# A change to a kernel

A Trainium2 kernel in Tile for eight cores. Each change is traced through the code before it is run; then its result is given, and at the end why.

## The inputs

From the reference program:

~~~python
D_MODEL = 2048
BATCH = 1
SEQ = 256
DEPTH = 1
EPS = 1e-6
SSM_D_INNER = 2 * D_MODEL
SSM_HEAD_DIM = 64
SSM_N_HEADS = SSM_D_INNER // SSM_HEAD_DIM
SSM_N_GROUPS = 8
SSM_HEADS_PER_GROUP = SSM_N_HEADS // SSM_N_GROUPS
SSM_D_STATE = 128
SSM_CONV = 4
SSM_CHUNK = 128
SSM_CONV_DIM = SSM_D_INNER + 2 * SSM_N_GROUPS * SSM_D_STATE
SSM_PROJ = SSM_D_INNER + SSM_CONV_DIM + SSM_N_HEADS
GDN_N_HEADS = 16
GDN_HEAD_K = 128
GDN_HEAD_V = 256
GDN_KEY_DIM = GDN_N_HEADS * GDN_HEAD_K
GDN_VAL_DIM = GDN_N_HEADS * GDN_HEAD_V
GDN_CONV = 4
GDN_CHUNK = 64
GDN_CONV_DIM = 2 * GDN_KEY_DIM + GDN_VAL_DIM
GDN_PROJ = GDN_CONV_DIM + GDN_VAL_DIM + 2 * GDN_N_HEADS
N_BRANCHES = 2
GATE_PROJ = N_BRANCHES * D_MODEL
IN_PROJ = SSM_PROJ + GDN_PROJ + GATE_PROJ
PEER_HEADS = 8
PEER_N_KEYS = 128
PEER_N_EXPERTS = PEER_N_KEYS * PEER_N_KEYS
PEER_D_KEY = 256
PEER_HALF = PEER_D_KEY // 2
PEER_TOPK = 16
PEER_TOKEN_BLOCK = 128
kernel_name = "hybrid_ssd_gdn_peer_block"
~~~

The reference program's inputs, by name, type and shape, before any split over the cores:

~~~text
x: bfloat16 [1, 256, 2048]
mix_norm_w: bfloat16 [1, 2048]
w_in: bfloat16 [1, 2048, 26720]
gate_b: bfloat16 [1, 2, 2048]
ssm_conv_w: bfloat16 [1, 4, 6144]
ssm_conv_b: bfloat16 [1, 6144]
ssm_dt_bias: bfloat16 [1, 64]
ssm_a_log: bfloat16 [1, 64]
ssm_d: bfloat16 [1, 64]
ssm_norm_w: bfloat16 [1, 4096]
gdn_conv_w: bfloat16 [1, 4, 8192]
gdn_dt_bias: bfloat16 [1, 16]
gdn_a_log: bfloat16 [1, 16]
gdn_norm_w: bfloat16 [1, 256]
w_branch_ssm: bfloat16 [1, 4096, 2048]
w_branch_gdn: bfloat16 [1, 4096, 2048]
w_out: bfloat16 [1, 2048, 2048]
ffn_norm_w: bfloat16 [1, 2048]
peer_w_q: bfloat16 [1, 2048, 2048]
peer_sub_keys: bfloat16 [1, 8, 2, 128, 128]
peer_u: bfloat16 [1, 16384, 2048]
peer_v: bfloat16 [1, 16384, 2048]
final_norm_w: bfloat16 [2048]
~~~

## The kernel

This version passes the check below. Parts that the changes do not touch are left out, as marked.

~~~python
from concourse import mybir
import concourse.bass as bass
from concourse.masks import make_identity
from concourse.kernels.custom_comms.mesh import (
    tile_mesh_allgather_device,
    tile_mesh_alltoall_device,
)
ACT = mybir.ActivationFunctionType
ALU = mybir.AluOpType
AX = mybir.AxisListType
F32 = mybir.dt.float32
BF16 = mybir.dt.bfloat16
I32 = mybir.dt.int32
U32 = mybir.dt.uint32
GRP = [list(range(8))]
EPS = 1e-6
GB = 10304
def input_shard_spec():
    c8 = ("core_a", "core_b", "hbm")
    return {
        "w_branch_ssm": (None, None, c8),
        "w_branch_gdn": (None, None, c8),
# ... lines 23 to 35 left out
DBG = None
def kernel(tc, ins, outs):
    nc = tc.nc
    V, S, G, T, SY = nc.vector, nc.scalar, nc.gpsimd, nc.tensor, nc.sync
    out = outs[0]
    pid = nc.partition_id()
    pid_s = pid
    def dump(name, ap, shape, dt=F32):
        if DBG is not None:
            d = nc.dram_tensor("dbg_" + name, list(shape), dt)
            G.dma_start(out=d[tuple(slice(None) for _ in shape)], in_=ap)
            DBG.append("dbg_" + name)
    from contextlib import ExitStack
    with ExitStack() as es:
        cst = es.enter_context(tc.tile_pool(name="cst", bufs=1))
        wp = es.enter_context(tc.tile_pool(name="wp", bufs=1))
        ur = es.enter_context(tc.tile_pool(name="ur", bufs=2))
        mid_es = ExitStack()
        mid = mid_es.enter_context(tc.tile_pool(name="mid", bufs=1))
        wk = mid_es.enter_context(tc.tile_pool(name="wk", bufs=2))
        ps = es.enter_context(tc.psum_pool(name="ps", bufs=3))
        ps2 = es.enter_context(tc.psum_pool(name="ps2", bufs=2))
        def rsqrt(x, shape):
            a = wk.tile(list(shape), F32, name="rq_a", tag="rqa", bufs=4)
            b = wk.tile(list(shape), F32, name="rq_b", tag="rqb", bufs=4)
            ai = a[:].bitcast(I32)
            V.tensor_scalar(ai, x.bitcast(I32), 1, None, ALU.logical_shift_right)
            V.tensor_scalar(ai, ai, -1.0, float(0x5F3759DF), ALU.mult, ALU.add)
            for it in range(2):
                V.scalar_tensor_tensor(b[:], a[:], -0.5, a[:], ALU.mult, ALU.mult)
                V.tensor_tensor(b[:], b[:], x, ALU.mult)
                V.scalar_tensor_tensor(x if it == 1 else a[:], b[:], 1.5, a[:], ALU.add, ALU.mult)
        def acc():
            return ps.tile([128, 512], F32, name="acc", tag="acc")
        def ch():
            return ps.tile([128, 512], F32, name="ch", tag="ch")
        def tpb(dt=BF16):
            return ps2.tile([128, 8, 128], dt, name="tpb", tag="tpb")
        def W16(name, slot):
            return wp.tile([128, 8192], BF16, name=name, tag=f"s{slot}")
        xst = W16("xst", 6)
        xs = xst[:, 0:4096].rearrange("p (a b) -> p a b", a=2)
        xn = xst[:, 4096:8192].rearrange("p (a b) -> p a b", a=2)
        xv = ins["x"][0].rearrange("(tt p) d -> p tt d", p=128)
        for tt in range(2):
            SY.dma_start(out=xs[:, tt, :], in_=xv[:, tt, :])
        cw = ur.tile([4, 2048], BF16, name="cw", tag="u")
        gcw = ins["gdn_conv_w"][0]
        scw = ins["ssm_conv_w"][0]
        scb = ins["ssm_conv_b"]
        mwr = wk.tile([32, 128], BF16, name="mwr", bufs=1)
        S.dma_start(out=mwr[0:16, :], in_=ins["mix_norm_w"][0].rearrange("(a b) -> a b", a=16))
        for (src, base, w, o) in ((gcw, 0, 256, 0), (gcw, 2048, 256, 256), (gcw, 4096, 512, 512),
                                  (scw, 0, 512, 1024), (scw, 4096, 128, 1536), (scw, 5120, 128, 1664)):
            S.dma_start(out=cw[0:4, o:o + w], in_=src[:, bass.ds(pid_s * w + base, w)])
        win = ins["w_in"][0].rearrange("(ko p) n -> p ko n", p=128)
        wsm = cst.tile([128, 16, 12], BF16, name="wsm")
        SY.dma_start(out=wsm[:, :, 0:8], in_=win[:, :, bass.ds(pid * 8 + 10240, 8)])
        SY.dma_start(out=wsm[:, :, 8:10], in_=win[:, :, bass.ds(pid * 2 + GB + 12304, 2)])
        SY.dma_start(out=wsm[:, :, 10:12], in_=win[:, :, bass.ds(pid * 2 + GB + 12288, 2)])
        sb12 = cst.tile([128, 12], BF16, name="sb12")
        V.memset(sb12[:], 0.0)
        al10 = cst.tile([128, 10], BF16, name="al10")
        SY.dma_start(out=sb12[:, 0:8], in_=ins["ssm_dt_bias"][0].partition_broadcast(128))
        SY.dma_start(out=sb12[:, 8:10], in_=ins["gdn_dt_bias"][0].partition_broadcast(128))
        SY.dma_start(out=al10[:, 0:8], in_=ins["ssm_a_log"][0].partition_broadcast(128))
        SY.dma_start(out=al10[:, 8:10], in_=ins["gdn_a_log"][0].partition_broadcast(128))
        def load_w(cols, t):
            n = sum(w for _, _, w in cols)
            tv = t[:, 0:16 * n].rearrange("p (ko n) -> p ko n", ko=16)
            o = 0
            for base, mul, w in cols:
                for kh in range(2):
                    SY.dma_start(out=tv[:, kh * 8:kh * 8 + 8, o:o + w],
                                 in_=win[:, kh * 8:kh * 8 + 8, bass.ds(pid * mul + base, w)])
                o += w
            return tv
        w_qk = load_w([(GB, 256, 256), (GB + 2048, 256, 256)], W16("w_qk", 0))
        brow = mid.tile([1, 768], BF16, name="brow")
        for (base, w, o) in ((0, 512, 0), (4096, 128, 512), (5120, 128, 640)):
            G.dma_start(out=brow[0:1, o:o + w], in_=scb[:, bass.ds(pid * w + base, w)])
        gnw = cst.tile([128, 256], BF16, name="gnw")
        SY.dma_start(out=gnw[:], in_=ins["gdn_norm_w"][0].partition_broadcast(128))
        itm = ur.tile([128, 1024], I32, name="itm", tag="u")
        iv = itm[:].rearrange("p (a b) -> p a b", a=8)
        skr = iv[:, 7, :].bitcast(BF16).rearrange("p (a b) -> p a b", a=2)
        SY.dma_start(out=skr, in_=ins["peer_sub_keys"][0, 0].rearrange("p k d -> k p d"))
        gbr = cw[0:2, 1792:2048]
        SY.dma_start(out=gbr, in_=ins["gate_b"][0])
        w_x = load_w([(4096, 512, 512)], W16("w_x", 2))
        bct = W16("bct", 3)
        w_bc = load_w([(8192, 128, 128), (9216, 128, 128)], bct)
        w_v = load_w([(GB + 4096, 512, 512)], W16("w_v", 1))
        dsk = cst.tile([128, 8], BF16, name="dsk")
        SY.dma_start(out=dsk[:], in_=ins["ssm_d"][0].partition_broadcast(128))
        snw = cst.tile([128, 512], BF16, name="snw")
        SY.dma_start(out=snw[:], in_=ins["ssm_norm_w"][0].partition_broadcast(128))
        w_zs = load_w([(0, 512, 512)], W16("w_zs", 4))
        w_zg = load_w([(GB + 8192, 512, 512)], W16("w_zg", 5))
        w_gt = load_w([(22624, 256, 256), (24672, 256, 256)], W16("w_gt", 6))
        ident = cst.tile([128, 128], BF16, name="ident")
        make_identity(nc, ident[:])
        onesf = cst.tile([128, 128], F32, name="onesf")
        V.memset(onesf[:], 1.0)
        onesb = cst.tile([1, 256], BF16, name="onesb")
        V.memset(onesb[:], 1.0)
        tri = cst.tile([128, 128], F32, name="tri")
        G.affine_select(tri[:], onesf[:], pattern=[[1, 128]], compare_op=ALU.is_ge, fill=0.0, base=0, channel_multiplier=-1)
        maskU = cst.tile([128, 128], BF16, name="maskU")
        V.memset(maskU[:], 0.0)
        G.affine_select(maskU[:], maskU[:], pattern=[[1, 128]], compare_op=ALU.is_ge, fill=-30000.0, base=0, channel_multiplier=-1)
        ii, jj, xr = iv[:, 0, :], iv[:, 1, :], iv[:, 2, :]
        G.iota(ii, pattern=[[1, 128]], base=0, channel_multiplier=0)
        G.iota(jj, pattern=[[0, 128]], base=0, channel_multiplier=1)
        iob = cst.tile([128, 128], BF16, name="iob")
        V.tensor_copy(iob[:], ii)
        iof16 = cst.tile([128, 16], F32, name="iof16")
        V.tensor_copy(iof16[:], ii[:, 0:16])
        mixT = cst.tile([128, 16], F32, name="mixT")
        pt = tpb()
        T.transpose(pt[:, 0, 0:16], mwr[0:16, :], ident[0:16, 0:16])
        V.tensor_copy(mixT[:], pt[:, 0, 0:16])
        xnT = bct[:, 4096:8192].rearrange("p (a b) -> p a b", a=16)
        ss = cst.tile([128, 2], F32, name="ss")
        ss2 = cst.tile([128, 2, 2], F32, name="ss2")
        for tt in range(2):
            S.activation(xn[:, tt, 0:1024], xs[:, tt, 0:1024], ACT.Square, accum_out=ss2[:, tt, 0:1])
            V.scalar_tensor_tensor(xn[:, tt, 1024:2048], xs[:, tt, 1024:2048], 1.0, xs[:, tt, 1024:2048], ALU.mult, ALU.mult, accum_out=ss2[:, tt, 1:2])
            V.tensor_tensor(ss[:, tt:tt + 1], ss2[:, tt, 0:1], ss2[:, tt, 1:2], ALU.add)
            V.tensor_scalar(ss[:, tt:tt + 1], ss[:, tt:tt + 1], 1.0 / 2048, EPS, ALU.mult, ALU.add)
            rsqrt(ss[:, tt:tt + 1], [128, 1])
            V.tensor_scalar(xn[:, tt, :], xs[:, tt, :], ss[:, tt:tt + 1], None, ALU.mult)
            for hf in range(2):
                pt = tpb()
                for k in range(8):
                    ko = hf * 8 + k
                    T.transpose(pt[:, k, :], xn[:, tt, ko * 128:(ko + 1) * 128], ident[:])
                if hf == 0 or tt == 0:
                    V.tensor_tensor(xnT[:, hf * 8:hf * 8 + 8, tt * 128:(tt + 1) * 128], pt[:],
                                    mixT[:, hf * 8:hf * 8 + 8].unsqueeze(2).to_broadcast([128, 8, 128]), ALU.mult)
                else:
                    for k in range(8):
                        ko = hf * 8 + k
                        S.mul(xnT[:, ko, tt * 128:(tt + 1) * 128], pt[:, k, :], mixT[:, ko:ko + 1])
        negA = cst.tile([128, 10], F32, name="negA")
        S.activation(negA[:], al10[:], ACT.Exp)
        V.tensor_scalar(negA[:], negA[:], -1.0, None, ALU.mult)
        pss = ch()
        for tt in range(2):
            for ko in range(16):
                T.matmul(pss[:, tt * 12:tt * 12 + 12], xnT[:, ko, tt * 128:(tt + 1) * 128], wsm[:, ko, :], start=ko == 0, stop=ko == 15)
        sm = cst.tile([128, 2, 12], F32, name="sm")
        V.tensor_tensor(sm[:], pss[:, 0:24].rearrange("p (a b) -> p a b", a=2), sb12[:].unsqueeze(1).to_broadcast([128, 2, 12]), ALU.add)
        sp = cst.tile([128, 2, 10], F32, name="sp")
        S.activation(sp[:], sm[:, :, 0:10], ACT.Softplus)
        beta = cst.tile([128, 2, 2], F32, name="beta")
        S.activation(beta[:], sm[:, :, 10:12], ACT.Tanh, scale=0.5)
        V.tensor_scalar(beta[:], beta[:], 0.5, 0.5, ALU.mult, ALU.add)
        dta = cst.tile([128, 2, 10], F32, name="dta")
        V.tensor_tensor(dta[:], sp[:], negA[:].unsqueeze(1).to_broadcast([128, 2, 10]), ALU.mult)
        pcs = ch()
        for tt in range(2):
            T.matmul(pcs[:, tt * 20:tt * 20 + 10], tri[:], dta[:, tt, :], start=True, stop=True)
            T.matmul(pcs[:, tt * 20 + 10:tt * 20 + 20], onesf[:], dta[:, tt, :], start=True, stop=True)
        cs = cst.tile([128, 2, 20], F32, name="cs")
        V.tensor_copy(cs[:], pcs[:, 0:40].rearrange("p (a b) -> p a b", a=2))
        ecs = cst.tile([128, 2, 10], F32, name="ecs")
        S.activation(ecs[:], cs[:, :, 0:10], ACT.Exp)
        tend = cst.tile([128, 2, 10], F32, name="tend")
        V.tensor_tensor(tend[:], cs[:, :, 10:20], cs[:, :, 0:10], ALU.subtract)
        S.activation(tend[:], tend[:], ACT.Exp)
        def decay(tt, h0, n, d):
            R = ch()
            Rv = R[:, 0:n * 128].rearrange("p (a b) -> p a b", a=n)
            T.matmul(Rv, ident[:], maskU[:].unsqueeze(1).to_broadcast([128, n, 128]), start=True, stop=False)
            for i in range(n):
                T.matmul(Rv[:, i, :], dta[:, tt, h0 + i:h0 + i + 1].to_broadcast([128, 128]), tri[:], start=False, stop=i == n - 1)
            df = wk.tile([128, 4, 128], F32, name="df", tag="f2k", bufs=2)
            V.tensor_tensor(df[:, 0:n, :], Rv, cs[:, tt, h0:h0 + n].unsqueeze(2).to_broadcast([128, n, 128]), ALU.subtract)
            S.activation(d, df[:, 0:n, :], ACT.Exp)
        dec = mid.tile([128, 2, 10, 128], BF16, name="dec")
        for tt in range(2):
            decay(tt, 8, 2, dec[:, tt, 8:10, :])
        cwT = cst.tile([128, 14, 4], F32, name="cwT")
        dgt = W16("diag", 7)
        diag = dgt[:, 0:14 * 4 * 128].rearrange("p (j k c) -> p j k c", j=14, k=4)
        pt = tpb()
        for j in range(14):
            T.transpose(pt[:, 0, j * 4:j * 4 + 4], cw[:, j * 128:(j + 1) * 128], ident[0:4, 0:4])
        V.tensor_copy(cwT[:], pt[:, 0, 0:56].rearrange("p (j k) -> p j k", j=14))
        for j in range(14):
            for k in range(4):
                (V if j < 8 else G).tensor_scalar(diag[:, j, k, :], ident[:], cwT[:, j, k:k + 1], None, ALU.mult)
        Mk = mid.tile([128, 7, 128], BF16, name="Mk")
        V.tensor_tensor(xr, ii, jj, ALU.bitwise_xor)
        for k in range(7):
            sh = iv[:, 3 + k % 4, :]
            V.tensor_scalar(sh, xr, k, None, ALU.logical_shift_right)
            V.tensor_scalar(Mk[:, k, :], sh, 1, None, ALU.is_equal)
        gb = cst.tile([128, 2, 2], F32, name="gb")
        pt = tpb()
        for ct in range(2):
            T.transpose(pt[:, ct, 0:2], gbr[:, ct * 128:(ct + 1) * 128], ident[0:2, 0:2])
            V.tensor_scalar(gb[:, :, ct], pt[:, ct, 0:2], 0.5, None, ALU.mult)
        skT = cst.tile([128, 2, 128], F32, name="skT")
        pt = tpb()
        for p in range(2):
            T.transpose(pt[:, p, :], skr[:, p, :], ident[:])
        V.tensor_copy(skT[:], pt[:, 0:2, :])
        pT = mid.tile([128, 14, 260], BF16, name="pT")
        G.memset(pT[:, :, 0:3], 0.0)
        ev = [0]
        def evac(o, i):
            ev[0] += 1
            if ev[0] % 2:
                V.tensor_copy(o, i)
            else:
                S.copy(o, i)
        def projT(w, wo, j):
            a = acc()
            for ko in range(16):
                T.matmul(a[:, 0:256], w[:, ko, wo:wo + 128], xnT[:, ko, :], start=ko == 0, stop=ko == 15)
            evac(pT[:, j, 3:259], a[:, 0:256])
        def projN(w, tt):
            a = acc()
            for ko in range(16):
                T.matmul(a[:], xnT[:, ko, tt * 128:(tt + 1) * 128], w[:, ko, :], start=ko == 0, stop=ko == 15)
            return a
        def convN(js, tt, dst, bias):
            a = acc()
            for n, j in enumerate(js):
                sl = a[:, n * 128:(n + 1) * 128]
                for k in range(4):
                    T.matmul(sl, pT[:, j, tt * 128 + k:tt * 128 + k + 128], diag[:, j, k, :], start=k == 0, stop=(k == 3 and not bias))
                if bias:
                    T.matmul(sl, onesb[0:1, 0:128], brow[0:1, (j - 8) * 128:(j - 7) * 128], start=False, stop=True)
            S.activation(dst, a[:, 0:len(js) * 128], ACT.Silu)
        def convT(j, dst):
            a = acc()
            for k in range(4):
                T.matmul(a[:, 0:256], diag[:, j, k, :], pT[:, j, k:k + 256], start=k == 0, stop=False)
            T.matmul(a[:, 0:256], brow[0:1, (j - 8) * 128:(j - 7) * 128], onesb[0:1, :], start=False, stop=True)
            S.activation(dst, a[:, 0:256], ACT.Silu)
        qk = mid.tile([128, 2, 512], BF16, name="qk")
        vv = mid.tile([128, 2, 512], BF16, name="vv")
        xx = mid.tile([128, 2, 512], BF16, name="xx")
        Bn = mid.tile([128, 128], BF16, name="Bn")
        BT = mid.tile([128, 256], BF16, name="BT")
        CT = mid.tile([128, 256], BF16, name="CT")
        for j in range(4):
            projT(w_qk, j * 128, j)
        for tt in range(2):
            for h0 in (0, 4):
                decay(tt, h0, 4, dec[:, tt, h0:h0 + 4, :])
        for tt in range(2):
            convN([0, 1, 2, 3], tt, qk[:, tt, :], False)
        LT = mid.tile([128, 4, 128], BF16, name="LT")
        AT = mid.tile([128, 4, 128], BF16, name="AT")
        kdec = mid.tile([128, 2, 128], BF16, name="kdec")
        gq = mid.tile([128, 2, 2, 128], BF16, name="gq")
        rqk = cst.tile([128, 2, 4], F32, name="rqk")
        rkb = cst.tile([128, 2, 2], F32, name="rkb")
        rkbg = cst.tile([128, 2, 2], F32, name="rkbg")
        rqg = cst.tile([128, 2, 2], F32, name="rqg")
        rke = cst.tile([128, 2, 2], F32, name="rke")
        for tt in range(2):
            sq = wk.tile([128, 512], F32, name="sq", tag="f2k", bufs=2)
# ... lines 303 to 313 left out
            for h in range(2):
                q_ = qk[:, tt, h * 128:(h + 1) * 128]
                k_ = qk[:, tt, 256 + h * 128:256 + (h + 1) * 128]
                nn = wk.tile([128, 5, 128], BF16, name="nn")
# ... lines 318 to 330 left out
                nT = wk.tile([128, 3, 128], BF16, name="nT")
# ... lines 332 to 340 left out
        for tt in range(2):
            L2 = LT[:, tt * 2:tt * 2 + 2, :]
            X = wk.tile([128, 2, 128], BF16, name=f"X{tt}")
            XT = wk.tile([128, 2, 128], BF16, name=f"XT{tt}")
            for k in range(7):
                ck = wk.tile([128, 2, 128], BF16, name=f"ck{tt}", bufs=2)
# ... lines 347 to 357 left out
                P1 = wk.tile([128, 2, 128], BF16, name=f"P1{tt}", tag=f"P1{tt}", bufs=2)
# ... lines 359 to 364 left out
                if k < 6:
                    for i in range(2):
                        T.matmul(z3[:, i, :], XT[:, i, :], P1[:, i, :], start=True, stop=True)
                    Xn = wk.tile([128, 2, 128], BF16, name=f"X{tt}")
                    V.tensor_tensor(Xn[:], X[:], z3, ALU.add)
                XTn = wk.tile([128, 2, 128], BF16, name=f"XT{tt}")
                V.tensor_tensor(XTn[:], XT[:], z2, ALU.add)
                XT = XTn
                if k < 6:
                    X = Xn
            XTs.append(XT)
        yT = cst.tile([128, 2, 2, 4, 128], BF16, name="yT")
# ... lines 377 to 380 left out
        def finish_y(y, br, tt):
            pt = tpb()
            for j in range(4):
                T.transpose(pt[:, j, :], y[:, j * 128:(j + 1) * 128], ident[:])
            V.tensor_copy(yT[:, br, tt, :, :], pt[:, 0:4, :])
            tile_mesh_allgather_device(tc, yflat[br][:, tt], yT[:, br, tt, :, :].rearrange("p a b -> p (a b)"),
                                       "R p f -> S p R f", replica_groups=GRP)
# ... lines 388 to 394 left out
        for tt in range(2):
            convN([8, 9, 10, 11], tt, xx[:, tt, :], True)
        h0 = mid.tile([128, 512], BF16, name="h0")
        ysum = []
        for tt in range(2):
            pcb = ch()
            T.matmul(pcb[:, 0:128], BT[:, tt * 128:(tt + 1) * 128], CT[:, tt * 128:(tt + 1) * 128], start=True, stop=True)
            cb = wk.tile([128, 128], BF16, name="cb")
            V.tensor_copy(cb[:], pcb[:, 0:128])
            x3 = xx[:, tt, :].rearrange("p (a b) -> p a b", a=8)
            xdt = wk.tile([128, 8, 64], BF16, name="xdt", tag="b1k", bufs=4)
            V.tensor_tensor(xdt[:], x3, sp[:, tt, 0:8].unsqueeze(2).to_broadcast([128, 8, 64]), ALU.mult)
            py = ch()
            for q in range(2):
                sc = wk.tile([128, 4, 128], BF16, name="sc", tag="b1k", bufs=4)
# ... lines 410 to 413 left out
            y1 = wk.tile([128, 512], F32, name="y1", tag="y1", bufs=2)
            V.tensor_tensor(y1[:].rearrange("p (a b) -> p a b", a=8), x3, dsk[:].unsqueeze(2).to_broadcast([128, 8, 64]), ALU.mult)
            V.tensor_tensor(y1[:], y1[:], py[:], ALU.add)
            if tt == 0:
                xde = wk.tile([128, 8, 64], BF16, name="xde", tag="b1k", bufs=4)
# ... lines 419 to 422 left out
            else:
                p_f = ch()
                T.matmul(p_f[:], CT[:, 128:256], h0[:], start=True, stop=True)
                yo = wk.tile([128, 512], F32, name="sq", tag="f2k", bufs=2)
# ... lines 427 to 433 left out
        for tt in range(2):
# ... lines 435 to 437 left out
        vn = mid.tile([128, 2, 512], BF16, name="vn")
        S1 = mid.tile([128, 2, 256], BF16, name="S1")
        osum = pT[:].rearrange("p a b -> p (a b)")[:, 0:2048].bitcast(F32).rearrange("p (a b) -> p a b", a=2)
        for tt in range(2):
            rhs = vb[:, 0, :]
            if tt == 1:
# ... lines 444 to 446 left out
                r = wk.tile([128, 512], BF16, name="r", tag="b1k", bufs=4)
# ... lines 448 to 464 left out
            oss = wk.tile([128, 2], F32, name="oss")
            for h in range(2):
                jk = wk.tile([128, 512], BF16, name="jk", tag="b1k", bufs=4)
# ... lines 468 to 472 left out
        for tt in range(2):
            a = projN(w_zs, tt)
            wz = wk.tile([128, 512], BF16, name="wz", tag="b1k", bufs=4)
# ... lines 476 to 478 left out
            oss = wk.tile([128, 2], F32, name="oss")
            jk = wk.tile([128, 512], BF16, name="jk", tag="b1k", bufs=4)
# ... lines 481 to 483 left out
            y = wk.tile([128, 512], BF16, name="y", tag="b1k", bufs=4)
            V.scalar_tensor_tensor(y[:], y1[:], oss[:, 0:1], snw[:], ALU.mult, ALU.mult)
            finish_y(y, 0, tt)
        for tt in range(2):
            a = projN(w_zg, tt)
            wz = wk.tile([128, 512], BF16, name="wz", tag="b1k", bufs=4)
            S.activation(wz[:], a[:], ACT.Silu)
            y = wk.tile([128, 512], BF16, name="y", tag="b1k", bufs=4)
# ... lines 492 to 495 left out
        def stage_ur(i):
            t = ur.tile([128, 2048], BF16, name="u", tag="u")
            SY.dma_start(out=t[:], in_=uv[i])
            urow[i] = t[:]
        def stage4(i0, slot):
            tv = W16(f"ust{i0}", slot)[:].rearrange("p (a d) -> p a d", a=4)
            for k in range(4):
                SY.dma_start(out=tv[:, k, :], in_=uv[i0 + k])
                urow[i0 + k] = tv[:, k, :]
        def load_b(nm, slot):
            tv = W16(nm, slot)[:].rearrange("p (k n) -> p k n", k=32)
            src = ins[nm][0].rearrange("(k p) n -> p k n", p=128)
            for q in range(2):
                SY.dma_start(out=tv[:, q * 16:q * 16 + 16, :], in_=src[:, q * 16:q * 16 + 16, :])
            return tv
# ... lines 511 to 516 left out
        xres = cst.tile([128, 512], BF16, name="xres")
        wff = cst.tile([128, 512], BF16, name="wff")
        fwB = cst.tile([128, 512], BF16, name="fwB")
# ... lines 520 to 526 left out
        selz = cst.tile([128, 240], BF16, name="selz")
        V.memset(selz[:], 0.0)
        m32 = cst.tile([128, 128], F32, name="m32")
        with nc.allow_low_precision(reason="0/1 sums"):
            V.tensor_reduce(selz[:, 112:128], ident[:].rearrange("p (r c) -> p c r", r=8), AX.X, ALU.add)
            tm32 = wk.tile([128, 32], F32, name="tm32", bufs=1)
            V.tensor_reduce(tm32[:], ident[:].rearrange("p (r c) -> p c r", r=4), AX.X, ALU.add)
        V.tensor_scalar(m32[:].rearrange("p (r c) -> p r c", r=4), tm32[:].unsqueeze(1).to_broadcast([128, 4, 32]), 1.0 / 2048, None, ALU.mult)
        gT = cst.tile([128, 2, 2, 256], BF16, name="gT")
        mid_es.close()
        l8 = es.enter_context(tc.tile_pool(name="l8", bufs=1, reuse_waits="tile"))
        wk = es.enter_context(tc.tile_pool(name="wk2", bufs=2, reuse_waits="tile"))
        def A8(name, slot, shape, dt=BF16):
            return l8.tile(shape, dt, name=name, tag=f"l{slot}")
        ET = mybir.EngineType
        es.enter_context(tc.manual_schedule(engines={ET.PE, ET.DVE, ET.Activation, ET.SP}))
        for g in range(2):
            for ct in range(2):
                a = acc()
                for ko in range(16):
                    T.matmul(a[:, 0:256], w_gt[:, ko, g * 256 + ct * 128:g * 256 + ct * 128 + 128], xnT[:, ko, :], start=ko == 0, stop=ko == 15)
                S.activation(gT[:, g, ct, :], a[:, 0:256], ACT.Tanh, bias=gb[:, g, ct:ct + 1], scale=0.5)
            V.tensor_scalar(gT[:, g, :, :], gT[:, g, :, :], 0.5, 0.5, ALU.mult, ALU.add)
        wo = A8("wo", 2, [128, 2, 2048])
        SY.dma_start(out=wo[:], in_=ins["w_out"][0].rearrange("(c p) n -> p c n", p=128))
        wq = A8("wq", 3, [128, 16, 256])
        SY.dma_start(out=wq[:], in_=ins["peer_w_q"][0].rearrange("(k p) n -> p k n", p=128))
        UT = [None] * 4
        UTSLOT = (3, 6, 7, 4)
        def utr(i):
            q = i // 4
            if UT[q] is None:
                UT[q] = W16(f"UT{q}", UTSLOT[q])[:].rearrange("p (k e) -> p k e", k=16)
            for hf in range(2):
                pt = ps.tile([128, 8, 128], BF16, name="ut", tag="acc")
                for k in range(8):
                    ko = hf * 8 + k
                    T.transpose(pt[:, k, :], urow[i][:, ko * 128:(ko + 1) * 128], ident[:])
                evac(UT[q][:, hf * 8:hf * 8 + 8, (i % 4) * 128:(i % 4 + 1) * 128], pt[:])
        tm = wk.tile([128, 2, 256], F32, name="tm", tag="t2k", bufs=3)
        for ct in range(2):
            a = ch()
# ... lines 569 to 572 left out
        mix = wk.tile([128, 2, 256], BF16, name="mix", bufs=1)
        pw = A8("pw", 0, [128, 2, 2048])
        red2 = A8("red2", 1, [128, 2, 2048])
        for tt in range(2):
            sl = slice(tt * 128, (tt + 1) * 128)
            for ct in range(2):
                a = ch()
                for k in range(32):
                    T.matmul(a[:, 0:128], wbg[:, k, ct * 128:(ct + 1) * 128], yall[1][:, tt, k // 4, k % 4, :], start=k == 0, stop=k == 31)
                t = wk.tile([128, 128], F32, name="tms")
# ... lines 583 to 591 left out
        for i in range(2):
            utr(i)
        stage_ur(14)
        stage_ur(15)
        for i in range(2, 6):
            utr(i)
        ph = ch()
        T.matmul(ph[:], ident[:], xres[:], start=True, stop=False)
        for tt in range(2):
            for b in range(4):
                s = b * 32 + tt * 16
                T.matmul(ph[:], selz[:, 112 - s:240 - s], red2[:, tt, b * 512:(b + 1) * 512], start=False, stop=tt == 1 and b == 3)
        hs1 = wk.tile([128, 1], F32, name="hs1", bufs=1)
        hjk = wk.tile([128, 512], BF16, name="hjk", tag="jk1", bufs=1)
        S.activation(hjk[:], ph[:], ACT.Square, accum_out=hs1[:])
        def tok_rs(s):
            p_ = ch()
            T.matmul(p_[:, 0:1], m32[:], s[:], start=True, stop=True)
            V.tensor_scalar(s[:], p_[:, 0:1], EPS, None, ALU.add)
            rsqrt(s[:], [128, 1])
        tok_rs(hs1)
        hnr = wk.tile([128, 512], BF16, name="hnr", tag="r1", bufs=1)
        V.scalar_tensor_tensor(hnr[:], ph[:], hs1[:], wff[:], ALU.mult, ALU.mult)
        utr(6)
        utr(7)
        hhl = wk.tile([128, 2, 512], BF16, name="hhl", bufs=1)
        hnl = wk.tile([128, 512], BF16, name="hnl", bufs=1)
        pt = tpb()
        for j in range(4):
            T.transpose(pt[:, j, :], hnr[:, j * 128:(j + 1) * 128], ident[:])
        V.tensor_copy(hnl[:], pt[:, 0:4, :].rearrange("p a b -> p (a b)"))
        hnT = A8("hnT", 2, [128, 8, 512])
        tile_mesh_allgather_device(tc, hnT[:], hnl[:], "R p f -> S p R f", replica_groups=GRP)
        S.copy(hhl[:, 0, :], ph[:])
        V.tensor_tensor(hhl[:, 1, :], ph[:], hhl[:, 0, :], ALU.subtract)
        hv = hnT[:].rearrange("p r (j b t) -> p r j b t", j=4, b=4)
        for i in range(8, 13):
            utr(i)
        def hn(ko):
            return hv[:, :, ko % 4, ko // 4, :]
        def v3(a):
            return a.rearrange("p (r t) -> p r t", r=8)
        qT = wk.tile([128, 2, 256], F32, name="qT", tag="t2k", bufs=3)
        for p in range(2):
            a = ch()
            for ko in range(16):
                T.matmul(v3(a[:, 0:256]), wq[:, ko, p * 128:(p + 1) * 128], hn(ko), start=ko == 0, stop=ko == 15)
            S.copy(qT[:, p, :].rearrange("p (u r t) -> p r u t", u=2, r=8), a[:, 0:256].rearrange("p (r u t) -> p r u t", r=8, u=2))
        gall = A8("gall", 3, [128, 2, 128, 16])
        gin = A8("gin", 1, [128, 2, 8, 256])
        coef = A8("coef", 0, [128, 16, 256])
        def umm(i):
            a = acc()
            for ko in range(16):
                T.matmul(v3(a[:, 0:256]), UT[i // 4][:, ko, (i % 4) * 128:(i % 4 + 1) * 128], hn(ko), start=ko == 0, stop=ko == 15)
            S.activation(coef[:, i, :].rearrange("p (u r t) -> p r u t", u=2, r=8), a[:, 0:256].rearrange("p (r u t) -> p r u t", r=8, u=2), ACT.Gelu)
        vt = []
        vsrc = ins["peer_v"][0].rearrange("(i p) d -> p i d", p=128)
        VSLOT = (5, 2, 0, 1)
        def vload(p):
            q, h = divmod(p, 2)
            if h == 0:
                vt.append(W16(f"V{q}", VSLOT[q])[:].rearrange("p (i d) -> p i d", i=4))
            tv = vt[q]
            SY.dma_start(out=tv[:, h * 2:h * 2 + 2, :], in_=vsrc[:, q * 4 + h * 2:q * 4 + h * 2 + 2, :])
        def scores(tt):
            psc = ch()
            for p in range(2):
                T.matmul(psc[:, p * 128:(p + 1) * 128], qT[:, p, tt * 128:(tt + 1) * 128], skT[:, p, :], start=True, stop=True)
            sc = wk.tile([128, 2, 128], F32, name="sc2", tag="t1k", bufs=4)
            S.copy(sc[:], psc[:, 0:256].rearrange("p (a b) -> p a b", a=2))
            return sc
        def top16(vals, v, ix, n):
            V.max(v[:, 0:8], vals)
            V.max_index(ix[:, 0:8], v[:, 0:8], vals)
            c2 = wk.tile([128, 256], F32, name="c2", tag="t1k", bufs=4)
            V.match_replace(c2[:, 0:n], v[:, 0:8], vals, -3e38)
            V.max(v[:, 8:16], c2[:, 0:n])
            V.max_index(ix[:, 8:16], v[:, 8:16], c2[:, 0:n])
        def route(tt, sc):
            v16 = wk.tile([128, 2, 16], F32, name="v16")
            i16 = wk.tile([128, 2, 16], U32, name="i16")
            for p in range(2):
                top16(sc[:, p, :], v16[:, p, :], i16[:, p, :], 128)
            i16f = wk.tile([128, 2, 16], F32, name="i16f")
            V.tensor_copy(i16f[:], i16[:])
            cand = wk.tile([128, 16, 16], F32, name="cand", tag="t1k", bufs=4)
            V.tensor_tensor(cand[:], v16[:, 0, :].unsqueeze(2).to_broadcast([128, 16, 16]),
                            v16[:, 1, :].unsqueeze(1).to_broadcast([128, 16, 16]), ALU.add)
            tv_ = wk.tile([128, 16], F32, name="tv")
            ti_ = wk.tile([128, 16], U32, name="ti")
            top16(cand[:].rearrange("p a b -> p (a b)"), tv_[:], ti_[:], 256)
            info = wk.tile([128, 3, 16], BF16, name="info")
            gx = wk.tile([128, 16], F32, name="gx")
            gs = wk.tile([128, 1], F32, name="gs")
            V.tensor_scalar(gs[:], tv_[:, 0:1], -1.0, None, ALU.mult)
            S.activation(gx[:], tv_[:], ACT.Exp, bias=gs[:])
            ab = wk.tile([128, 2, 16], U32, name="ab")
            V.tensor_scalar(ab[:, 0, :], ti_[:], 4, None, ALU.logical_shift_right)
            V.tensor_scalar(ab[:, 1, :], ti_[:], 15, None, ALU.bitwise_and)
            abf = wk.tile([128, 2, 16], F32, name="abf")
            V.tensor_copy(abf[:], ab[:])
            for w in range(2):
                oh = wk.tile([128, 16, 16], F32, name="oh", tag="t1k", bufs=4)
                V.tensor_tensor(oh[:], abf[:, w, :].unsqueeze(2).to_broadcast([128, 16, 16]),
                                iof16[:].unsqueeze(1).to_broadcast([128, 16, 16]), ALU.is_equal)
                V.tensor_tensor(oh[:], oh[:], i16f[:, w, :].unsqueeze(1).to_broadcast([128, 16, 16]), ALU.mult)
                with nc.allow_low_precision(reason="indices up to 127 are exact in bf16"):
                    V.tensor_reduce(info[:, w, :], oh[:], AX.X, ALU.add)
            gs2 = wk.tile([128, 1], F32, name="gs2")
            V.tensor_reduce(gs2[:], gx[:], AX.X, ALU.add)
            V.reciprocal(gs2[:], gs2[:])
            V.tensor_scalar(info[:, 2, :], gx[:], gs2[:], None, ALU.mult)
            return info
        slots = {}
        def send_info(tt, info):
            pt = tpb()
            for w in range(3):
                T.transpose(pt[0:16, w, :], info[:, w, :], ident[:])
            i48 = wk.tile([16, 3, 128], BF16, name="i48")
            V.tensor_copy(i48[:], pt[0:16, 0:3, :])
            slot = wk.tile([128, 3, 16], BF16, name="slot")
            tile_mesh_alltoall_device(tc, slot[:], i48[:], "R k v (S t) -> S (R k) v t", replica_groups=GRP)
            slots[tt] = slot
        def slf_of(tt):
            slf = wk.tile([128, 3, 16], F32, name="slf")
            V.tensor_copy(slf[:], slots[tt][:])
            return slf
        def gates(tt, slf, t4):
            pg = ch()
            for t in range(4):
                tk = t4 * 4 + t
                A_ = wk.tile([128, 128], BF16, name="A_", bufs=4)
                B_ = wk.tile([128, 128], BF16, name="B_", bufs=4)
                V.tensor_scalar(A_[:], iob[:], slf[:, 0, tk:tk + 1], slf[:, 2, tk:tk + 1], ALU.is_equal, ALU.mult)
                V.tensor_scalar(B_[:], iob[:], slf[:, 1, tk:tk + 1], None, ALU.is_equal)
                T.matmul(pg[:, t * 128:(t + 1) * 128], B_[:], A_[:], start=True, stop=True)
            S.copy(gall[:, tt, :, t4 * 4:t4 * 4 + 4].rearrange("p i t -> p t i"), pg[:].rearrange("p (t i) -> p t i", t=4))
        def send_gates(tt):
            tile_mesh_alltoall_device(tc, gin[:, tt], gall[:, tt].rearrange("p (s i) t -> p s (i t)", s=8), "R p S f -> S p R f", replica_groups=GRP)
        def gate_coef(tt, i):
            c3 = coef[:, i, tt * 128:(tt + 1) * 128].rearrange("p (r t) -> p r t", r=8)
            V.tensor_tensor(c3, c3, gin[:, tt].rearrange("p r (i t) -> p r i t", i=16)[:, :, i, :], ALU.mult)
        sc0 = scores(0)
        sc1 = scores(1)
        vload(0)
        umm(0)
        info0 = route(0, sc0)
        umm(1)
        umm(2)
        umm(3)
        send_info(0, info0)
        umm(4)
        utr(13)
        info1 = route(1, sc1)
        umm(5)
        utr(14)
        umm(6)
        utr(15)
        send_info(1, info1)
        umm(7)
        slf0 = slf_of(0)
        umm(8)
        gates(0, slf0, 0)
        gates(0, slf0, 1)
        umm(9)
        gates(0, slf0, 2)
        umm(10)
        gates(0, slf0, 3)
        send_gates(0)
        for p in range(1, 8):
            vload(p)
        slf1 = slf_of(1)
        umm(11)
        gates(1, slf1, 0)
        umm(12)
        gates(1, slf1, 1)
        umm(13)
        gates(1, slf1, 2)
        umm(14)
        gates(1, slf1, 3)
        send_gates(1)
        umm(15)
        for tt in range(2):
            for i in range(16):
                gate_coef(tt, i)
        part = W16("part", 3)[:, 0:4096].rearrange("p (a b) -> p a b", a=2)
        red = A8("red", 2, [128, 2, 2048])
        for tt in range(2):
            for b in range(4):
                a = acc()
                for i in range(16):
                    T.matmul(a[:], coef[:, i, tt * 128:(tt + 1) * 128], vt[i // 4][:, i % 4, b * 512:(b + 1) * 512],
                             start=i == 0, stop=i == 15)
                evac(part[:, tt, b * 512:(b + 1) * 512], a[:])
                if b % 2:
                    sl = slice((b - 1) * 512, (b + 1) * 512)
                    tile_mesh_alltoall_device(tc, red[:, tt, sl], part[:, tt, sl], "R (S t) d -> S (R t) d", replica_groups=GRP)
        pf = ch()
        for k in range(2):
            T.matmul(pf[:], ident[:], hhl[:, k, :], start=k == 0, stop=False)
        for tt in range(2):
            for b in range(4):
                s = b * 32 + tt * 16
                T.matmul(pf[:], selz[:, 112 - s:240 - s], red[:, tt, b * 512:(b + 1) * 512], start=False, stop=tt == 1 and b == 3)
        fss = cst.tile([128, 1], F32, name="fss")
        fjk = wk.tile([128, 512], BF16, name="fjk", tag="jk1", bufs=1)
        S.activation(fjk[:], pf[:], ACT.Square, accum_out=fss[:])
        tok_rs(fss)
        fo = wk.tile([128, 512], BF16, name="fo", tag="r1", bufs=1)
        V.scalar_tensor_tensor(fo[:], pf[:], fss[:], fwB[:], ALU.mult, ALU.mult)
        fall = A8("fall", 3, [128, 8, 512])
        tile_mesh_allgather_device(tc, fall[:], fo[:], "R p f -> S p R f", replica_groups=GRP)
        ov = out[0].rearrange("(u r t) d -> u t r d", u=2, r=8)
        for b in range(4):
            for u in range(2):
                p0 = b * 32 + u * 16
                (SY if u else S).dma_start(out=ov[u][:, :, b * 512:(b + 1) * 512], in_=fall[p0:p0 + 16, :, :])
~~~

## The check

Each version is built for the chip and then run in the instruction-level simulator with its race detector on. The run must end, and the outputs must be finite and agree with the reference within bounds. A version can fail by a data race, a semaphore race, a deadlock, NaN or inf, wrong values, a read of memory that it has not written, or a refusal by the build. The simulator fills memory that was never written with NaN and refuses most reads of bytes that still belong to an earlier tile. Tile gives a tile its slot at its first write; tiles of one tag take their slots in the order in which the code first writes them, while other ready work may be reordered; a deadlock over slots is found when the kernel is built. The race detector takes semaphore waits and drains, with what follows from them, as order. Queue order serves between TensorE's matmuls and transposes, except in the row-tile case below; on another engine it does not order a compute instruction's write after an earlier compute instruction's read, whatever the distance. It also counts as data races, when nothing orders them, two engines on one PSUM bank and 32-partition quadrant, reads included; two matmuls from different row tiles of one tiling mode into one bank and quadrant; and two Pool instructions in which different Q7 cores both read or both write the same 16 partitions, the cores being counted from each operand's start partition. A wait on an engine's compute instruction covers its earlier compute instructions. Most reads of SBUF or PSUM bytes last written under another tensor's name are refused, padding included.

## Change 1, to the kernel above

~~~diff
--- before.py
+++ after.py
@@ -65,6 +65,12 @@
                 V.scalar_tensor_tensor(b[:], a[:], -0.5, a[:], ALU.mult, ALU.mult)
                 V.tensor_tensor(b[:], b[:], x, ALU.mult)
                 V.scalar_tensor_tensor(x if it == 1 else a[:], b[:], 1.5, a[:], ALU.add, ALU.mult)
+        epst = cst.tile([128, 1], F32, name="epst")
+        V.memset(epst[:], EPS)
+        S.preload_act_table(ACT.Sqrt)
+        def rsq1(x, src, scale):
+            S.activation(x, src, ACT.Sqrt, bias=epst[:], scale=scale)
+            V.reciprocal(x, x)
         def acc():
             return ps.tile([128, 512], F32, name="acc", tag="acc")
         def ch():
@@ -83,12 +89,25 @@
         gcw = ins["gdn_conv_w"][0]
         scw = ins["ssm_conv_w"][0]
         scb = ins["ssm_conv_b"]
-        mwr = wk.tile([32, 128], BF16, name="mwr", bufs=1)
-        S.dma_start(out=mwr[0:16, :], in_=ins["mix_norm_w"][0].rearrange("(a b) -> a b", a=16))
+        itm = ur.tile([128, 1024], I32, name="itm", tag="u")
+        iv = itm[:].rearrange("p (a b) -> p a b", a=8)
+        mwr = iv[0:16, 6, 0:64].bitcast(BF16)
+        S.dma_start(out=mwr, in_=ins["mix_norm_w"][0].rearrange("(a b) -> a b", a=16))
         for (src, base, w, o) in ((gcw, 0, 256, 0), (gcw, 2048, 256, 256), (gcw, 4096, 512, 512),
                                   (scw, 0, 512, 1024), (scw, 4096, 128, 1536), (scw, 5120, 128, 1664)):
             S.dma_start(out=cw[0:4, o:o + w], in_=src[:, bass.ds(pid_s * w + base, w)])
         win = ins["w_in"][0].rearrange("(ko p) n -> p ko n", p=128)
+        def load_w(cols, t):
+            n = sum(w for _, _, w in cols)
+            tv = t[:, 0:16 * n].rearrange("p (ko n) -> p ko n", ko=16)
+            o = 0
+            for base, mul, w in cols:
+                for kh in range(2):
+                    SY.dma_start(out=tv[:, kh * 8:kh * 8 + 8, o:o + w],
+                                 in_=win[:, kh * 8:kh * 8 + 8, bass.ds(pid * mul + base, w)])
+                o += w
+            return tv
+        w_qk = load_w([(GB, 256, 256), (GB + 2048, 256, 256)], W16("w_qk", 0))
         wsm = cst.tile([128, 16, 12], BF16, name="wsm")
         SY.dma_start(out=wsm[:, :, 0:8], in_=win[:, :, bass.ds(pid * 8 + 10240, 8)])
         SY.dma_start(out=wsm[:, :, 8:10], in_=win[:, :, bass.ds(pid * 2 + GB + 12304, 2)])
@@ -100,24 +119,11 @@
         SY.dma_start(out=sb12[:, 8:10], in_=ins["gdn_dt_bias"][0].partition_broadcast(128))
         SY.dma_start(out=al10[:, 0:8], in_=ins["ssm_a_log"][0].partition_broadcast(128))
         SY.dma_start(out=al10[:, 8:10], in_=ins["gdn_a_log"][0].partition_broadcast(128))
-        def load_w(cols, t):
-            n = sum(w for _, _, w in cols)
-            tv = t[:, 0:16 * n].rearrange("p (ko n) -> p ko n", ko=16)
-            o = 0
-            for base, mul, w in cols:
-                for kh in range(2):
-                    SY.dma_start(out=tv[:, kh * 8:kh * 8 + 8, o:o + w],
-                                 in_=win[:, kh * 8:kh * 8 + 8, bass.ds(pid * mul + base, w)])
-                o += w
-            return tv
-        w_qk = load_w([(GB, 256, 256), (GB + 2048, 256, 256)], W16("w_qk", 0))
         brow = mid.tile([1, 768], BF16, name="brow")
         for (base, w, o) in ((0, 512, 0), (4096, 128, 512), (5120, 128, 640)):
             G.dma_start(out=brow[0:1, o:o + w], in_=scb[:, bass.ds(pid * w + base, w)])
         gnw = cst.tile([128, 256], BF16, name="gnw")
         SY.dma_start(out=gnw[:], in_=ins["gdn_norm_w"][0].partition_broadcast(128))
-        itm = ur.tile([128, 1024], I32, name="itm", tag="u")
-        iv = itm[:].rearrange("p (a b) -> p a b", a=8)
         skr = iv[:, 7, :].bitcast(BF16).rearrange("p (a b) -> p a b", a=2)
         SY.dma_start(out=skr, in_=ins["peer_sub_keys"][0, 0].rearrange("p k d -> k p d"))
         gbr = cw[0:2, 1792:2048]
@@ -153,7 +159,7 @@
         V.tensor_copy(iof16[:], ii[:, 0:16])
         mixT = cst.tile([128, 16], F32, name="mixT")
         pt = tpb()
-        T.transpose(pt[:, 0, 0:16], mwr[0:16, :], ident[0:16, 0:16])
+        T.transpose(pt[:, 0, 0:16], mwr, ident[0:16, 0:16])
         V.tensor_copy(mixT[:], pt[:, 0, 0:16])
         xnT = bct[:, 4096:8192].rearrange("p (a b) -> p a b", a=16)
         ss = cst.tile([128, 2], F32, name="ss")
@@ -162,8 +168,7 @@
             S.activation(xn[:, tt, 0:1024], xs[:, tt, 0:1024], ACT.Square, accum_out=ss2[:, tt, 0:1])
             V.scalar_tensor_tensor(xn[:, tt, 1024:2048], xs[:, tt, 1024:2048], 1.0, xs[:, tt, 1024:2048], ALU.mult, ALU.mult, accum_out=ss2[:, tt, 1:2])
             V.tensor_tensor(ss[:, tt:tt + 1], ss2[:, tt, 0:1], ss2[:, tt, 1:2], ALU.add)
-            V.tensor_scalar(ss[:, tt:tt + 1], ss[:, tt:tt + 1], 1.0 / 2048, EPS, ALU.mult, ALU.add)
-            rsqrt(ss[:, tt:tt + 1], [128, 1])
+            rsq1(ss[:, tt:tt + 1], ss[:, tt:tt + 1], 1.0 / 2048)
             V.tensor_scalar(xn[:, tt, :], xs[:, tt, :], ss[:, tt:tt + 1], None, ALU.mult)
             for hf in range(2):
                 pt = tpb()
@@ -229,7 +234,7 @@
         Mk = mid.tile([128, 7, 128], BF16, name="Mk")
         V.tensor_tensor(xr, ii, jj, ALU.bitwise_xor)
         for k in range(7):
-            sh = iv[:, 3 + k % 4, :]
+            sh = iv[:, 3 + k % 3, :]
             V.tensor_scalar(sh, xr, k, None, ALU.logical_shift_right)
             V.tensor_scalar(Mk[:, k, :], sh, 1, None, ALU.is_equal)
         gb = cst.tile([128, 2, 2], F32, name="gb")
@@ -255,7 +260,7 @@
             a = acc()
             for ko in range(16):
                 T.matmul(a[:, 0:256], w[:, ko, wo:wo + 128], xnT[:, ko, :], start=ko == 0, stop=ko == 15)
-            evac(pT[:, j, 3:259], a[:, 0:256])
+            S.copy(pT[:, j, 3:259], a[:, 0:256])
         def projN(w, tt):
             a = acc()
             for ko in range(16):
@@ -547,13 +552,14 @@
                     T.matmul(a[:, 0:256], w_gt[:, ko, g * 256 + ct * 128:g * 256 + ct * 128 + 128], xnT[:, ko, :], start=ko == 0, stop=ko == 15)
                 S.activation(gT[:, g, ct, :], a[:, 0:256], ACT.Tanh, bias=gb[:, g, ct:ct + 1], scale=0.5)
             V.tensor_scalar(gT[:, g, :, :], gT[:, g, :, :], 0.5, 0.5, ALU.mult, ALU.add)
+        S.preload_act_table(ACT.Sqrt)
         wo = A8("wo", 2, [128, 2, 2048])
         SY.dma_start(out=wo[:], in_=ins["w_out"][0].rearrange("(c p) n -> p c n", p=128))
         wq = A8("wq", 3, [128, 16, 256])
         SY.dma_start(out=wq[:], in_=ins["peer_w_q"][0].rearrange("(k p) n -> p k n", p=128))
         UT = [None] * 4
         UTSLOT = (3, 6, 7, 4)
-        def utr(i):
+        def utr(i, both=None):
             q = i // 4
             if UT[q] is None:
                 UT[q] = W16(f"UT{q}", UTSLOT[q])[:].rearrange("p (k e) -> p k e", k=16)
@@ -562,7 +568,7 @@
                 for k in range(8):
                     ko = hf * 8 + k
                     T.transpose(pt[:, k, :], urow[i][:, ko * 128:(ko + 1) * 128], ident[:])
-                evac(UT[q][:, hf * 8:hf * 8 + 8, (i % 4) * 128:(i % 4 + 1) * 128], pt[:])
+                (both or (V.tensor_copy if hf == 0 else S.copy))(UT[q][:, hf * 8:hf * 8 + 8, (i % 4) * 128:(i % 4 + 1) * 128], pt[:])
         tm = wk.tile([128, 2, 256], F32, name="tm", tag="t2k", bufs=3)
         for ct in range(2):
             a = ch()
@@ -607,8 +613,7 @@
         def tok_rs(s):
             p_ = ch()
             T.matmul(p_[:, 0:1], m32[:], s[:], start=True, stop=True)
-            V.tensor_scalar(s[:], p_[:, 0:1], EPS, None, ALU.add)
-            rsqrt(s[:], [128, 1])
+            rsq1(s[:], p_[:, 0:1], 1.0)
         tok_rs(hs1)
         hnr = wk.tile([128, 512], BF16, name="hnr", tag="r1", bufs=1)
         V.scalar_tensor_tensor(hnr[:], ph[:], hs1[:], wff[:], ALU.mult, ALU.mult)
@@ -647,12 +652,14 @@
             S.activation(coef[:, i, :].rearrange("p (u r t) -> p r u t", u=2, r=8), a[:, 0:256].rearrange("p (r u t) -> p r u t", r=8, u=2), ACT.Gelu)
         vt = []
         vsrc = ins["peer_v"][0].rearrange("(i p) d -> p i d", p=128)
-        VSLOT = (5, 2, 0, 1)
-        def vload(p):
+        VSLOT = (2, 0, 1, 5)
+        def vload(p, gate=None):
             q, h = divmod(p, 2)
             if h == 0:
                 vt.append(W16(f"V{q}", VSLOT[q])[:].rearrange("p (i d) -> p i d", i=4))
             tv = vt[q]
+            if gate is not None:
+                S.copy(tv[0:1, h * 2, 0:1], gate)
             SY.dma_start(out=tv[:, h * 2:h * 2 + 2, :], in_=vsrc[:, q * 4 + h * 2:q * 4 + h * 2 + 2, :])
         def scores(tt):
             psc = ch()
@@ -735,75 +742,104 @@
         sc0 = scores(0)
         sc1 = scores(1)
         vload(0)
+        def vg(p, i):
+            vload(p, coef[0:1, i, 0:1])
+        info0 = route(0, sc0)
         umm(0)
-        info0 = route(0, sc0)
+        vg(1, 0)
         umm(1)
         umm(2)
+        vg(2, 2)
         umm(3)
+        umm(4)
         send_info(0, info0)
-        umm(4)
-        utr(13)
-        info1 = route(1, sc1)
+        vg(3, 4)
         umm(5)
-        utr(14)
+        vg(4, 5)
+        slf0 = slf_of(0)
         umm(6)
-        utr(15)
-        send_info(1, info1)
+        gates(0, slf0, 0)
         umm(7)
-        slf0 = slf_of(0)
+        vg(5, 7)
+        gates(0, slf0, 1)
+        gates(0, slf0, 2)
         umm(8)
-        gates(0, slf0, 0)
-        gates(0, slf0, 1)
-        umm(9)
-        gates(0, slf0, 2)
-        umm(10)
         gates(0, slf0, 3)
         send_gates(0)
-        for p in range(1, 8):
-            vload(p)
+        info1 = route(1, sc1)
+        vg(6, 8)
+        umm(9)
+        umm(10)
+        vg(7, 10)
+        utr(13, S.copy)
+        utr(14, S.copy)
+        umm(11)
+        utr(15, S.copy)
+        umm(12)
+        send_info(1, info1)
+        umm(13)
         slf1 = slf_of(1)
-        umm(11)
+        for i in range(14):
+            gate_coef(0, i)
+        umm(14)
         gates(1, slf1, 0)
-        umm(12)
         gates(1, slf1, 1)
-        umm(13)
+        umm(15)
+        gate_coef(0, 14)
+        gate_coef(0, 15)
         gates(1, slf1, 2)
-        umm(14)
         gates(1, slf1, 3)
         send_gates(1)
-        umm(15)
-        for tt in range(2):
-            for i in range(16):
-                gate_coef(tt, i)
+        S.preload_act_table(ACT.Sqrt)
         part = W16("part", 3)[:, 0:4096].rearrange("p (a b) -> p a b", a=2)
         red = A8("red", 2, [128, 2, 2048])
-        for tt in range(2):
-            for b in range(4):
-                a = acc()
-                for i in range(16):
-                    T.matmul(a[:], coef[:, i, tt * 128:(tt + 1) * 128], vt[i // 4][:, i % 4, b * 512:(b + 1) * 512],
-                             start=i == 0, stop=i == 15)
-                evac(part[:, tt, b * 512:(b + 1) * 512], a[:])
-                if b % 2:
-                    sl = slice((b - 1) * 512, (b + 1) * 512)
-                    tile_mesh_alltoall_device(tc, red[:, tt, sl], part[:, tt, sl], "R (S t) d -> S (R t) d", replica_groups=GRP)
+        def vmm(tt, b):
+            a = acc()
+            for i in range(16):
+                T.matmul(a[:], coef[:, i, tt * 128:(tt + 1) * 128], vt[i // 4][:, i % 4, b * 512:(b + 1) * 512], start=i == 0, stop=i == 15)
+            evac(part[:, tt, b * 512:(b + 1) * 512], a[:])
+        def vsend(tt, b0, n):
+            sl = slice(b0 * 512, (b0 + n) * 512)
+            tile_mesh_alltoall_device(tc, red[:, tt, sl], part[:, tt, sl], "R (S t) d -> S (R t) d", replica_groups=GRP)
+        def vsel(tt, b, stop=False):
+            s = b * 32 + tt * 16
+            T.matmul(pf[:], selz[:, 112 - s:240 - s], red[:, tt, b * 512:(b + 1) * 512], start=False, stop=stop)
+        vmm(0, 0)
+        for i in range(16):
+            gate_coef(1, i)
+        vmm(0, 1)
+        vsend(0, 0, 2)
+        vmm(0, 2)
+        vmm(0, 3)
+        vsend(0, 2, 2)
+        vmm(1, 0)
         pf = ch()
         for k in range(2):
             T.matmul(pf[:], ident[:], hhl[:, k, :], start=k == 0, stop=False)
-        for tt in range(2):
-            for b in range(4):
-                s = b * 32 + tt * 16
-                T.matmul(pf[:], selz[:, 112 - s:240 - s], red[:, tt, b * 512:(b + 1) * 512], start=False, stop=tt == 1 and b == 3)
+        vmm(1, 1)
+        vsend(1, 0, 2)
+        for b in range(4):
+            vsel(0, b)
+        vmm(1, 2)
+        vsend(1, 2, 1)
+        vsel(1, 0)
+        vsel(1, 1)
+        vmm(1, 3)
+        vsend(1, 3, 1)
+        vsel(1, 2)
+        vsel(1, 3, True)
         fss = cst.tile([128, 1], F32, name="fss")
         fjk = wk.tile([128, 512], BF16, name="fjk", tag="jk1", bufs=1)
         S.activation(fjk[:], pf[:], ACT.Square, accum_out=fss[:])
         tok_rs(fss)
         fo = wk.tile([128, 512], BF16, name="fo", tag="r1", bufs=1)
-        V.scalar_tensor_tensor(fo[:], pf[:], fss[:], fwB[:], ALU.mult, ALU.mult)
-        fall = A8("fall", 3, [128, 8, 512])
-        tile_mesh_allgather_device(tc, fall[:], fo[:], "R p f -> S p R f", replica_groups=GRP)
-        ov = out[0].rearrange("(u r t) d -> u t r d", u=2, r=8)
-        for b in range(4):
-            for u in range(2):
-                p0 = b * 32 + u * 16
-                (SY if u else S).dma_start(out=ov[u][:, :, b * 512:(b + 1) * 512], in_=fall[p0:p0 + 16, :, :])
+        fall = A8("fall", 3, [128, 2, 8, 256])
+        ov = out[0].rearrange("(u r t) (b w c) -> u b w t r c", u=2, r=8, b=4, w=2)
+        for w in range(2):
+            cs_ = slice(w * 256, (w + 1) * 256)
+            V.scalar_tensor_tensor(fo[:, cs_], pf[:, cs_], fss[:], fwB[:, cs_], ALU.mult, ALU.mult)
+            tile_mesh_allgather_device(tc, fall[:, w], fo[:, cs_], "R p f -> S p R f", replica_groups=GRP, stream=f"out{w}")
+            for b in range(4):
+                for u in range(2):
+                    p0 = b * 32 + u * 16
+                    (SY if u else S).dma_start(out=ov[u, b, w], in_=fall[p0:p0 + 16, w, :, :])
~~~

### Trace

1. Hunks in order.
- `epst`, `S.preload_act_table(ACT.Sqrt)`, `rsq1`: a [128,1] F32 constant, and Sqrt plus reciprocal.
- `itm` moves up and `mwr` becomes `iv[0:16, 6, 0:64]` in bf16, tag "u".
- `load_w` and `w_qk` move earlier on SP.
- The transpose takes `mwr`; the norm uses `rsq1`.
- `sh` uses rows 3 to 5; `projT` evacuates by `S.copy`.
- A second Sqrt preload; `utr` takes an engine argument.
- `tok_rs` reads PSUM through `rsq1`.
- `VSLOT` becomes (2, 0, 1, 5); `vload` takes a gate written by `S.copy`.
- The umm, route, gates and utr order is rewritten.
- `vmm`, `vsend`, `vsel` interleave; `pf` is taken earlier.
- `fall` becomes [128,2,8,256], with two gathers and stores by `w`.

2. Does `mwr` overlap anything in `itm`? Rows are 0 `ii`, 1 `jj`, 2 `xr`, 7 `skr`, and `3 + k % 3` gives 3,4,5,3,4,5,3. Row 6 belongs to `mwr` alone; 64 int32 are 128 bf16, matching the 16 by 128 load. The DMA writes all 16 partitions before the transpose reads them. Tag "u" has two slots for `cw` and `itm`, so their swapped first-write order costs nothing.

3. `rsq1`: `epst` is filled by `V.memset` before use. The value is sqrt(src*scale + EPS), then a reciprocal, the same mean-square formula as before. In `tok_rs`, ScalarE reads `p_[:, 0:1]` from PSUM in F32, which is legal. The Trainium skill's ScalarE page gives 58 ULP as the measured worst sqrt on [1,2), with a loose generation budget; for F32 feeding bf16 outputs this is harmless. The printed lines do not show the builder's handling of `preload_act_table`; it is taken as a table load only.

4. PSUM: "acc" 3, "ch" 3 and "tpb" 2 fill 8 banks, unchanged. `pf` is held from after `vmm(1, 0)`; by then every `pg` has a printed `S.copy`. `tok_rs(fss)` needs one more "ch" bank, with two left. `pf` is opened with `start=k == 0` and closed by `vsel(1, 3, True)`; the `vmm` groups between lie in other banks. All eight `vsel` shifts occur once, each after its `vsend`.

5. Output: `fall[p0:p0 + 16, w]` is [16,8,256], and `ov[u, b, w]` is t, r, c = 16, 8, 256. Columns b*512 + w*256 + c match the old layout. `fall` in l3 follows `gall`, whose last read is in `send_gates(1)`.

6. `gate_coef(0, i)` for i below 14 follows umm 0 to 13 in code, and 14 and 15 follow `umm(15)`. `gate_coef(1, i)` runs before `vmm(1, 0)`. Each coefficient is gated once per half. The values are right if the order can run.

7. Question: can each gated copy obtain its V slot? `es.enter_context(tc.manual_schedule(engines={ET.PE, ET.DVE, ET.Activation, ET.SP}))` fixes PE and ACT order. The copy `S.copy(tv[0:1, h * 2, 0:1], gate)` is the first write of V1, V2 and V3, at `vg(2, 2)`, `vg(4, 5)` and `vg(6, 8)`; V0 is first written by `vload(0)`. In the old order `utr(13)` stood before every `vload` from 1 on. Now `utr(13, S.copy)` stands after `vg(7, 10)`. So the location of `urow[13]` decides.

8. The staging call of row 13 is left out, so its slot is not printed. The visible lines constrain it. `stage_ur(14)` and `stage_ur(15)` come just after `utr(0)` and `utr(1)`, which points to rows 0 and 1 in the two-slot `ur` pool. The other twelve rows then fit three `stage4` tiles, 2 to 5, 6 to 9 and 10 to 13; the separate loop `range(2, 6)` agrees with that. Row 13 would then lie in a `wp` slot.

9. Which `wp` slot could it be? `UTSLOT = (3, 6, 7, 4)` is written at `utr(0)`, `utr(4)`, `utr(8)` and `utr(12)`, all before `utr(13)`. Were row 13 in one of those slots, the passing version's evacuation would wait for a transpose far behind it on PE, and PE would stop before it. That leaves slots 0, 1, 2 and 5, exactly the V slots.

10. Follow slot 1, V2. ACT reaches `vg(4, 5)` after Gelu 5, and its copy needs the row-13 tile released, hence both halves of `utr(13)`. PE goes on: `umm(6)`, `umm(7)` and `umm(8)` can take the banks of umm 3, 4 and 5. `umm(9)` needs the bank of umm 6, whose Gelu stands behind `vg(4, 5)` on ACT. PE stops before `utr(13)`. Each waits for the other.

11. Slot 5, V3, is the latest case. ACT holds at `vg(6, 8)` after Gelu 8. PE can issue `umm(9)` in the bank of umm 6, `umm(10)` in that of umm 7, and the first half of `utr(13)` in that of umm 8. The second half needs the bank of umm 9, whose Gelu is behind the held copy. The tile is not released, so the cycle stands. Slot 0 blocks at `vg(2, 2)`, earlier still. Slot 2 blocks `vload(0)` on SP and then the write of the same tile in `vg(1, 0)`.

12. Could row 13 sit in `ur` instead? Then `stage_ur(15)` would wait on SP until `utr(13)`, and the ACT copies would not need that slot; no cycle. The printed order around `utr(0)` and `utr(1)` speaks against it but does not exclude it.

13. Remaining places: the t1k sequence within `route` is unchanged, and `send_info`, `slf_of` and `gates` keep producer before consumer on each engine. The gate copies are bf16 into SBUF, then overwritten by the DMA on a tracked tile.

14. Weighing: values, ranges and PSUM use hold. The only serious fault is the slot cycle between the gated copies on ACT and `utr(13)` on PE. It is met when the kernel is built, on every schedule, if row 13 is staged in a `wp` slot, as the visible lines indicate. The forecast is a deadlock, with doubt left by the unprinted staging calls.

Verdict before the run: it deadlocks (chance of passing: 42 in 100).

### Result

The version deadlocked.

~~~text
concourse.bass_interp.DeadlockException: Deadlock detected!
Tile ut_2669 (needed by I-2670, InstMatmult from kernel.py::570) is waiting for a slot of tag 'acc' of pool 'ps' (bufs=3); all of that tag's slots are held by acc_2621, acc_2639, ut_2659.
Tile V3_2618 (needed by I-2619, InstTensorCopy from kernel.py::662) is waiting for a slot of tag 's5' of pool 'wp' (bufs=1); all of that tag's slots are held by ust10_1878.
Tile fall_3146 (needed by I-3150, InstRemoteDMABroadcastHostgenTriggerAnt from custom_comms/mesh.py::135) is waiting for a slot of tag 'l3' of pool 'l8' (bufs=1); all of that tag's slots are held by gall_2224.
If the tiles on a line above must be live at the same time, raise bufs= for their tag or give some of them another tag.
Core 0, ins I-2620, InstDMACopy from kernel.py::663 deadlocked waiting for instruction I-2619, InstTensorCopy from kernel.py::662 to complete in instruction I-2620
Core 0, ins I-2638, InstActivation from kernel.py::652 deadlocked waiting for instruction I-2619, InstTensorCopy from kernel.py::662 to start in instruction I-2638
Core 0, ins I-2656, InstActivation from kernel.py::652 deadlocked waiting for instruction I-2638, InstActivation from kernel.py::652 to start in instruction I-2656
Core 0, ins I-2657, InstTensorCopy from kernel.py::662 deadlocked waiting for instruction I-2656, InstActivation from kernel.py::652 to complete in instruction I-2657
Core 0, ins I-2658, InstDMACopy from kernel.py::663 deadlocked waiting for instruction I-2657, InstTensorCopy from kernel.py::662 to complete in instruction I-2658
Core 0, ins I-2658, InstDMACopy from kernel.py::663 deadlocked waiting for instruction I-2620, InstDMACopy from kernel.py::663 to start in instruction I-2658
Core 0, ins I-2668, InstTensorCopy from kernel.py::571 deadlocked waiting for instruction I-2657, InstTensorCopy from kernel.py::662 to start in instruction I-2668
[cut]
~~~

## Trying a fix

Step 11 found it in its slot 5 case: `V3_2618`, first written by `vg(6, 8)`, waits for `s5`, held by `ust10_1878`; `ut_2669`, second half of `utr(13, S.copy)`, lacks an `acc` bank. A repair must put `utr(13, S.copy)` before `vg(6, 8)`.

~~~diff
--- before.py
+++ after.py
@@ -768,9 +768,9 @@
         send_gates(0)
         info1 = route(1, sc1)
+        utr(13, S.copy)
         vg(6, 8)
         umm(9)
         umm(10)
         vg(7, 10)
-        utr(13, S.copy)
         utr(14, S.copy)
         umm(11)
~~~

Both halves of `utr(13, S.copy)` now reuse `acc` banks freed by Gelu 6 and 7, ahead of the gated copy on ACT, so `s5` is freed before V3 needs it. Rows 14 and 15 likely lie in the `ur` pool and can stay. No tile or bank is added. The `fall` line should vanish with the cycle. The remaining risk is a hidden race, perhaps in the split final gathers with their new `stream` names. Chance of passing: 76 in 100.

The patched version passed the check.

The run confirms that the slot cycle is gone and that no race, wrong value or second deadlock appears behind it in the check; the patched version was not run on a chip. The patch cures the fault and keeps the gated loads. It gives up only that `umm(9)` and `umm(10)` stood ahead of row 13's transposes. "must put" is too strong: by the code, V3's two loads could instead stay where they are without their gate copies, so that only SP would wait for slot 5; this was not tried. Moving `vg(6, 8)` alone behind `utr(13, S.copy)` would not do, since `vg(7, 10)` would then read `vt[3]` before `vload(6)` appends it.

## Why change 1 failed

The rule comes from the code and the message: on an engine whose order `manual_schedule` fixes, a first write that waits for a slot blocks that engine, and where the tag has one slot (`bufs=1`), the slot's last reader must not depend on work behind it.

In the earlier passing kernel `VSLOT = (5, 2, 0, 1)` gave slot 5 to V0, whose first write was `vload(0)`, a plain SP DMA with no gate copy, so ACT stayed free until `utr(13)`.

On a chip. The build stops while the instructions are being ordered, so no program exists and nothing reaches a chip.

The trace in hindsight. The forecast of a deadlock was right, and step 11's slot 5 case decided it. The result settles steps 8 and 9, which rested on the left-out staging calls: row 13 is in slot 5, and step 12's `ur` alternative falls.

Step 10 names the wrong place for PE's stop in its hypothetical slot 1 case: "`umm(9)` needs the bank of umm 6 ... PE stops before `utr(13)`". PE would stop earlier, at `gates(0, slf0, 3)`: it takes the fourth `pg` on three "ch" banks, and the `S.copy` of the first stands behind `vg(4, 5)`. The cycle itself would remain; that case was not run.

To carry over. When a change makes or moves the first write of a tile in a reused slot, find the slot's last reader and check that it does not depend, by queue order or through any wait, such as one for a PSUM bank, on work queued behind that write on the write's engine.
